# A change to a kernel

A Trainium2 kernel in raw Bass. Each change is traced through the code before it is run; then its result is given, and at the end why.

## The inputs

From the reference program:

~~~python
D_MODEL = 1024
BATCH = 1
SEQ = 1024
DEPTH = 1
DEC_BATCH = 8
DEC_SEQ = 4
PAST_LEN = 1024
PAGE_SIZE = 128
PLE_DIM = 256
GROUP_W = D_MODEL // 4
CONV_W = 3
POOL_WINDOWS = (2, 4, 8, 16)
POOL_GW = GROUP_W // len(POOL_WINDOWS)
POOL_BUF = max(POOL_WINDOWS) - 1
DSA_HEADS = 4
DSA_HD = GROUP_W // DSA_HEADS
IDX_HEADS = 8
IDX_HD = 64
IDX_SCALE = IDX_HEADS ** -0.5 * IDX_HD ** -0.5
TOPK_MAX = 256
DIFF_HEADS = 4
DIFF_VD = GROUP_W // DIFF_HEADS
DIFF_QD = DIFF_VD // 2
D_FF = 2816
Q_BLOCK = 128
EPS = 1e-6
SPLIT_SIZES = (GROUP_W, GROUP_W, GROUP_W,
               GROUP_W,
               DSA_HEADS * DSA_HD, DSA_HD, DSA_HD,
               IDX_HEADS * IDX_HD, IDX_HEADS, IDX_HD,
               DIFF_HEADS * 2 * DIFF_QD, DIFF_HEADS * 2 * DIFF_QD, DIFF_HEADS * DIFF_VD)
D_IN = sum(SPLIT_SIZES)
kernel_name = 'hymba_style_hybrid_decode_step'
~~~

The reference program's inputs, by name, type and shape:

~~~text
x_prompt: float32 [1, 1024, 1024]
x_sample: float32 [8, 4, 1024]
state_conv_a: float32 [1, 8, 2, 256]
state_pool: float32 [1, 8, 15, 256]
state_ffn: float32 [1, 8, 2, 2816]
cache_c_k: float32 [80, 1, 128, 64]
cache_c_v: float32 [80, 1, 128, 64]
cache_c_idx: float32 [80, 1, 128, 64]
cache_d_k: float32 [80, 1, 128, 4, 64]
cache_d_v: float32 [80, 1, 128, 4, 64]
page_table: int32 [8, 8]
p_prompt: float32 [1, 1, 1024, 256]
p_sample: float32 [1, 8, 4, 256]
norm_mix: float32 [1, 1024]
w_in: float32 [1, 1024, 2760]
conv_a: float32 [1, 3, 256]
pool_maps: float32 [1, 4, 64, 64]
pool_scale: float32 [1, 256]
diff_lambda: float32 [1, 4, 32]
diff_subln: float32 [1, 64]
w_out: float32 [1, 1024, 1024]
norm_ffn: float32 [1, 1024]
w_gate: float32 [1, 1024, 2816]
w_up: float32 [1, 1024, 2816]
conv_ffn: float32 [1, 3, 2816]
w_down: float32 [1, 2816, 1024]
norm_ple: float32 [1, 1024]
w_ple_gate: float32 [1, 1024, 1024]
w_ple: float32 [1, 256, 1024]
norm_final: float32 [1024]
~~~

## The kernel

This version passes the check below. Parts that the changes do not touch are left out, as marked.

~~~python
import math
from contextlib import ExitStack
import numpy as np
import concourse.bass as bass
from concourse import mybir
P = 128
D = 1024
KC = D // P
SEQ, DB, DT = 1024, 8, 4
NS = DB * DT
NT = SEQ + NS
QT = SEQ // P
PAST, PAGE = 1024, 128
NPG = PAST // PAGE
NK = PAST + NS
# ... lines 16 to 19 left out
HD = 64
# ... lines 21 to 30 left out
NBP = SEQ - NA
CB = NB // 2
# ... lines 33 to 40 left out
GB, PV, CQ, DQ = 0, 2, 4, 6
KC2, DK, GC, GH, CV, DV, KI2, QI = 0, 1, 3, 5, 5, 3, 7, 8
NZS = 12
TILES = list(range(TA, QT))
SC_AT = {i: sum((j + 1) * P for j in TILES if j < i) for i in TILES}
# ... lines 46 to 56 left out
FSPLIT = 12
# ... lines 58 to 63 left out
    at, out = 0, {}
# ... lines 65 to 75 left out
def ff_block(kind, f, half=0):
# ... lines 77 to 90 left out
    for kind in ("g", "u"):
# ... lines 92 to 122 left out
FIRST_Q = {q[4]: n for n, q in reversed(list(enumerate(QUANTA)))}
PROMPT = ("diff", "dsa")
ITEMS = [("none", 0, 0)] * 2
for kind in PROMPT:
# ... lines 127 to 149 left out
NU_A = 4
# ... lines 151 to 154 left out
        place = 4 * (u // 2) + u % 2
    else:
        v = u - NU_A
        place = 4 * (IDX_STEP + v // 6) + (0, 0, 1, 1, 2, 3)[v % 6]
# ... lines 159 to 165 left out
    for place, w in places:
# ... lines 167 to 204 left out
    kind, f, c = QUANTA[n][:3]
    last = limit(n + 2)
    if kind in ("pb", "out", "d"):
# ... lines 208 to 210 left out
        last = min(last, limit(down))
        at = put(FREE_AT, min(DONE[gate] + 1, limit(gate + 2)), gate)
        at = put(CONV_AT, min(at + 1, last), f)
        at = put(TANH_AT, min(at + 1, last), f)
        tanh_at = at
        at = put(MUL_AT, min(max(at, DONE[n] + 1), last), f)
# ... lines 217 to 220 left out
for s in range(NZ + 2, NFIRST):
    if s in SKIPPED:
        continue
    first = limit(FIRST_Q[s])
    at = put(HI_AT, min(DONE[LAST_Q[s - 3]] + 2, first), s)
# ... lines 226 to 272 left out
page_places(IDX_PAGES_AT, [(b, g) for g in range(NPG) for b in range(DB)], 4 * PROJ_END, 4 * SIDX_STEP - 4)
for j in range(DB // 2):
    own = [(j, b, g) for b in range(2) for g in range(NPG)]
    page_places(KEYS_AT, own, 4 * SDIFF[j - 1] + 1 if j else 4 * B_FIRST - 2, 4 * SDIFF[j] - 2)
    page_places(VALUES_AT, own, 4 * SDIFF[j - 1] + 10 if j else 4 * B_FIRST - 2, 4 * SDIFF[j] + 6)
for j in range(DB // 2):
    page_places(DSA_PAGES_AT, [(j, b, g) for b in range(2) for g in range(NPG)],
# ... lines 280 to 300 stand in the diff
    u16, bf16 = mybir.dt.uint16, mybir.dt.bfloat16
    ALU, ACT, AX = mybir.AluOpType, mybir.ActivationFunctionType, mybir.AxisListType
    with ExitStack() as ctx:
        def sb(name, shape, dt=f32):
            return ctx.enter_context(nc.sbuf_tensor(name, shape, dt))
        def sem(name):
            return ctx.enter_context(nc.semaphore(name))
        AT_H = 0
        AT_XA = AT_H + KC * NT
        AT_XB = AT_XA + 2 * KC * NA
        AT_Z = AT_XB + 2 * KC * NB
        AT_W = AT_Z + NZS * NT
        AT_TN = AT_W + 6 * KC * P
        AT_TOK = AT_TN + 2720
# ... lines 315 to 317 left out
        def at(name, shape, word, dt=f32):
# ... lines 319 to 323 left out
        H = at("H", [P, KC, NT], AT_H)
# ... lines 325 to 328 left out
        Z = at("Z", [P, NZS, NT], AT_Z)
# ... lines 330 to 333 left out
        dtok, ctok = at("dtok", [P, QT + 1, 256], AT_TOK), at("ctok", [P, QT + 1, 72], AT_TOK + (QT + 1) * 256)
# ... lines 335 to 339 left out
        SC = at("SC", [P, SC_N], AT_XB)
# ... lines 341 to 344 left out
        JUNK = AT_XB + SC_N + 2 * SEQ + 6 * NA
        junk_b = at("junk_b", [P, NK], JUNK, u16)
        act_junk, ones_b = at("act_junk", [P, NK], JUNK + NK // 2, bf16), at("ones_b", [P, NK], JUNK + NK // 2, u16)
        od, osqs, omean, orstd = (at(name, [P, 64], JUNK + NK + 64 * a) for a, name in enumerate(("od", "osqs", "omean", "orstd")))
# ... lines 349 to 352 left out
        so_rows = at("so_rows", [P, 256], AT_XA + KC * NA + NPG * 256)
        qcz, qdz = at("qcz", [P, DB // 2, 32], AT_Z + KI2 * NT + 4096), at("qdz", [P, 2, DB, 32], AT_Z + KI2 * NT + 4224)
        so = at("so", [P, DB, 64], AT_Z + KI2 * NT + 4736)
        ge_a, gv_a = at("ge_a", [P, 2, NA + 2], AT_TN), at("gv_a", [P, 2, NA + 2], AT_TN + 2 * NA + 8)
        T1_b = at("T1_b", [P, NK], AT_TN + 4 * NA + 16, u16)
        ot, yt = at("ot", [P, 256], AT_TN + 2208), at("yt", [P, 256], AT_TN + 2464)
# ... lines 359 to 383 left out
        wcol, wcp = tiny[:, 0:2], tiny[:, 42:58]
# ... lines 385 to 392 left out
        eps = sb("eps", [P, 1])
        neghalf = sb("neghalf", [P, QT])
        subln = sb("subln", [P, 1])
        ps8 = ctx.enter_context(nc.psum_tensor("ps", [P, 8, 512], f32))
        spill = nc.dram_tensor("score_spill", (P, SC_N), f32, kind="Internal").ap()
        def c_(name, rows=P):
            at, n = CONST[name]
            return cst[0:rows, at:at + n]
        def early_(name, rows=P):
            at, n = EARLY[name]
            return early[0:rows, at:at + n]
        def p_(name):
            at, n = PARAM[name]
# ... lines 406 to 411 stand in the diff
        part_a, part_b = slice(0, NA), slice(NA, NT)
        class Chain:
            def __init__(self, eng, name):
# ... lines 415 to 441 left out
        def split_hi(act, slot, load_no):
            act.wait_ge(w_raw[slot], 16 * load_no)
            nc.scalar.activation(wh[:, slot], wr[:, slot], ACT.Copy).then_inc(w_hi, 1)
        def hi_of(act, s):
            split_hi(act, s % 3, s // 3 + 1)
        def split_lo(dve, s, slot):
            dve.wait_ge(w_hi, split_no(s) + 1)
            nc.vector.tensor_tensor(wl[:, slot], wr[:, slot], wh[:, slot].bitcast(f32), ALU.subtract).then_inc(w_lo, 1)
        def lo_of(dve, s):
            split_lo(dve, s, s % 3)
        def load_block(sp, block, slot):
            src = d["weights"][block] if type(block) is int else d["weights"][bass.ds(block, 1)].rearrange("o p k m -> p (o k) m")
            sp.dma_start(wr[:, slot], src).then_inc(w_raw[slot], 16)
        def three(t, w_at, x_at, k):
            return ((wh, wl, wh)[t])[:, w_at, k], (x_at[0], x_at[0], x_at[1])[t]
        class Norm:
# ... lines 458 to 470 left out
            def square(self, act, k):
                if k >= 3:
                    self.until(act, self.sum, k - 2)
                nc.scalar.activation(self.rows[0 if k == 0 else 1 + k % 2], self.src(k), ACT.Square).then_inc(self.sq, 1)
            def add(self, dve, k):
# ... lines 476 to 478 left out
                nc.vector.tensor_tensor(self.rows[0], self.rows[0], self.rows[1 + k % 2], ALU.add).then_inc(self.sum, 1)
# ... lines 480 to 484 left out
            def act_stat(self, act):
                self.until(act, self.stat, 1)
                last = nc.scalar.activation(stats[:, 0:self.full], self.sums[:, 0:self.full], ACT.Identity, bias=eps[:, :], scale=1.0 / D)
                if self.rest:
                    last = nc.scalar.activation(stats[0:NS, QT:QT + 1], self.sums[0:NS, self.full:self.full + 1], ACT.Identity,
                                                bias=eps[0:NS, :], scale=1.0 / D)
# ... lines 491 to 504 left out
                    last = nc.vector.tensor_scalar(diag_s[:, :], c_("ident", NS)[:, 0:NS], stats[0:NS, 10 + QT:11 + QT], None, ALU.mult)
# ... lines 506 to 519 left out
            def act_hi(self, act, k):
                self.until(act, self.xn, k + 1)
                nc.scalar.activation(self.split[0][:, k], self.rows[1 + k % 2], ACT.Copy).then_inc(self.hi, 1)
# ... lines 523 to 553 left out
        tr_mm, use_cp, pv_mm = sem("transposed"), sem("transposes_copied"), sem("values_product")
        ss_ready, head_rstd, yt_ready, o_read = sem("head_squares"), sem("head_rstd"), sem("tile_output"), sem("tile_read")
# ... lines 556 to 567 left out
        def real(n):
            return sum(item[0] != "none" for item in ITEMS[:max(n, 0)])
        def maps_of(n):
            return {"none": 0, "dsa": 1}.get(ITEMS[n][0], 2)
        def unit(n, m=0):
# ... lines 573 to 578 stand in the diff
            return n < A_END
        def logits(n, m=0):
            return (Pb_a if in_a(n) else Pb_b)[:, 2 if m else n % 2]
        def probs_t(n):
            return (PT_a if in_a(n) else PT_b)[:, n % 2]
# ... lines 584 to 591 left out
        def gate_up_a(f):
            slot = f % 8 if f < FSPLIT else low_slot(f)
# ... lines 594 to 596 left out
        def gate_up_split(f, high):
            slot = low_slot(f) + 2 * high
# ... lines 599 to 603 left out
        def pe_quantum(pe, n, j):
# ... lines 605 to 626 left out
            if kind == "d" and f >= QUADS:
                cols = slice(0, NA)
                chunk_no = FSPLIT + 2 * (f - QUADS) + k
                w, x = three(t, s % 3, (gate_up_split(chunk_no, True), gate_up_split(chunk_no, False)), 4 * k + c % 4)
            elif kind in ("g", "u") and f >= FSPLIT:
                cols = slice(0, NA)
                w, x = three(t, s % 3, (xl_a[:, k], xh_a[:, k]), k)
            elif kind == "d":
                cols = slice(0, NA)
                rows = 8 // count
                w, x = wr[:, s % 3, rows * j + c % rows], gate_up_a(4 * f + j)
            elif kind in ("g", "u"):
                cols = slice(0, NA)
                w, x = wr[:, s % 3, j], x_a[:, j]
            elif kind == "pb":
                cols = slice(0, CB)
                w, x = three(t, s % 3, (xh_b[:, k, c * CB:(c + 1) * CB], xl_b[:, k, c * CB:(c + 1) * CB]), k)
            else:
                cols = slice(0, NA)
# ... lines 646 to 666 left out
        def act_evacuate(act, n):
# ... lines 668 to 670 left out
            cols, w = (part_a, NA) if kind == "pa" else (slice(NA + c * CB, NA + (c + 1) * CB), CB)
            src = bank(6 + n % 2)[:, 0:w]
# ... lines 673 to 697 left out
        def act_free(act, place):
            for n in FREE_AT.get(place, ()):
# ... lines 700 to 702 left out
                if kind == "g":
# ... lines 704 to 706 left out
                    nc.scalar.activation(ge_a[:, f % 2, 2:2 + NA], bank(6 + n % 2)[:, 0:NA], ACT.Copy).then_inc(ag_cp, 1)
# ... lines 708 to 739 left out
        def dve_free(dve, link, place):
            for n in FREE_AT.get(place, ()):
                kind, f, c = QUANTA[n][:3]
                if kind == "out":
# ... lines 744 to 746 left out
                    nc.vector.tensor_tensor(H[:, f, part_a], H[:, f, part_a], bank(6 + n % 2)[:, 0:NA], ALU.add).then_inc(h_out_a, 1)
                if kind == "d":
# ... lines 749 to 751 left out
                    nc.vector.tensor_tensor(H[:, c, part_a], H[:, c, part_a], bank(6 + n % 2)[:, 0:NA], ALU.add).then_inc(h_ffn_a, 1)
# ... lines 753 to 796 left out
        def dve_conv(dve, link, c, second):
            cols, w = (part_b, NBP) if second else (part_a, NA)
            first = cols.start
# ... lines 800 to 824 left out
            nc.vector.tensor_tensor(H[:, GB + c, first:first + w], H[:, GB + c, first:first + w], T[:, 0:w], ALU.mult).then_inc(conv_done, 1)
# ... lines 826 to 828 left out
        def dve_pool(dve, link, c, second):
            cols, w = (part_b, NBP) if second else (part_a, NA)
            first = cols.start
# ... lines 832 to 873 left out
                double(E, A, 8)
                link(finish(0, A, 8))
                last = finish(1, E, 16)
# ... lines 877 to 885 stand in the diff
            if kind == "v":
                t = use[1]
# ... lines 888 to 908 stand in the diff
            act.wait_ge(tr_mm, TR_OF[use] + 1)
# ... lines 910 to 925 stand in the diff
            src = relu_a if u < NU_A else relu_b
            dst = SC_a[:, a:a + w] if u < NU_A else SC[:, SC_AT[i] + a:SC_AT[i] + a + w]
            return src[:, u % 2, :, 0:w], dst
# ... lines 929 to 941 left out
        def act_idx_unit(act, u):
# ... lines 943 to 949 left out
            nc.scalar.activation(idx_cols(u)[0], ps8[:, b:b + 2, 0:w], ACT.Relu, scale=IDX_SCALE).then_inc(idx_relu, 1)
        def dve_idx_unit(dve, link, u):
            i, a, w, p = UNITS[u]
            r, dst = idx_cols(u)
            diag = a + w == (i + 1) * P
            dve.wait_ge(idx_relu, u + 1)
            if u == 0:
                dve.wait_ge(use_cp, USE_OF["v", 2] + 1)
# ... lines 958 to 983 left out
        def dve_wsel(dve, link):
            dve.wait_ge(use_cp, USE_OF[("wcol",)] + 1)
            for g in range(2):
                link(nc.vector.tensor_tensor_reduce(out=small[:, 20:28], in0=wcp[:, 8 * g:8 * g + 8], in1=early_("hsel"), scale=1.0,
                                                    scalar=0.0, op0=ALU.mult, op1=ALU.add, accum_out=wcol[:, g:g + 1]))
                nc.vector.tensor_scalar(wsel[:, g], early_(f"sel{g}"), wcol[:, g:g + 1], None, ALU.mult).then_inc(wsel_set, 1)
        def pe_sidx(pe):
            for odd in range(2):
                pe.wait_ge(k_in[odd], 16 * NPG * DB // 2)
# ... lines 993 to 1016 left out
        def dve_sscore(dve):
# ... lines 1018 to 1020 left out
            nc.vector.tensor_tensor(SC[0:NS, SC_S + PAST:SC_N], bank(5)[0:NS, 128:128 + NS], c_("newmask", NS), ALU.add).then_inc(sscored, 1)
# ... lines 1022 to 1195 left out
            nc.vector.tensor_scalar(subln[:, :], p_("subln"), 1.0 - LAM_INIT, None, ALU.mult)
# ... lines 1197 to 1209 left out
        def pe_logits(pe, n):
# ... lines 1211 to 1234 left out
            elif kind == "sdiff":
                pe.wait_ge(copied, 2)
                pe.wait_ge(dk_in, 16 * 2 * NPG * (i + 1))
# ... lines 1238 to 1247 left out
            else:
                pe.wait_ge(c_in[i % 2], 16 * 4 * NPG * (i // 2 + 1))
                for m in range(2):
                    for half in range(1 if m else 2):
                        w = NS if m else 512
                        at = PAST * m + 512 * half
                        dst = flat(u + m)[0:32, half * 512:half * 512 + w]
                        keys = Z[:, KC2, SEQ:NT] if m else dsa_keys(i)[:, 512 * half:512 * half + 512]
                        nc.tensor.matmul(dst, qcz[:, i], keys, start=True, stop=False)
                        last = nc.tensor.matmul(dst, c_("rep", NS)[:, 32 * i:32 * i + 32], SC[0:NS, SC_S + at:SC_S + at + w],
                                                start=False, stop=True)
                    last.then_inc(qk_mm, 1)
        def pe_outputs(pe, n):
# ... lines 1261 to 1291 stand in the diff
            kind, i, h = ITEMS[n]
            if c >= chunks(n):
                return
# ... lines 1295 to 1324 stand in the diff
            for u in UNITS_AT.get(place, ()):
                pe_idx_unit(pe, u)
            if n == SIDX_STEP and p == 0:
# ... lines 1328 to 1332 left out
            if place == NORM_AT + 2:
                pe.wait_ge(o_read, 2 * TA)
# ... lines 1335 to 1341 left out
            if p == 2:
                for use in MISC_AT.get(n, ()):
                    pe_misc(pe, use)
                if n:
                    pe_transposes(pe, n - 1, 0)
            if p == 3 and n:
# ... lines 1348 to 1353 stand in the diff
                return
            act.wait_ge(neg_max, real(n) + 1)
            prompt = kind in PROMPT
            rows, S = (P, (i + 1) * P) if prompt else (sample_rows(kind), NK)
            for m in range(maps_of(n) if prompt else 1):
                col = 2 * (n % 2) + m
                p = logits(n, m)[0:rows, 0:S]
                last = nc.scalar.activation(p, p, ACT.Exp, bias=nm[0:rows, col:col + 1], scale=SCALE[kind], accum_out=sm[0:rows, col:col + 1])
            last.then_inc(exp_done, 1)
        def act_sample(act, n):
            kind, i, h = ITEMS[n]
            if kind not in ("sdiff", "sdsa"):
# ... lines 1366 to 1374 stand in the diff
            last.then_inc(use_cp, 1)
        def act_sample_back(act, n):
# ... lines 1377 to 1383 stand in the diff
            kind, i, h = ITEMS[n]
# ... lines 1385 to 1391 stand in the diff
            if c >= chunks(n):
                return
# ... lines 1394 to 1411 stand in the diff
            for h in range(4):
                half = slice(HD * (h % 2), HD * (h % 2) + HD)
                for par in range(2):
                    last = nc.scalar.activation(qcz[HD * par:HD * par + HD, :, par * 16 + h * 4:par * 16 + h * 4 + 4],
                                                samples(H[half, CQ + h // 2])[:, par:DB:2], ACT.Copy)
# ... lines 1417 to 1423 left out
        def act_mix_a(act):
            act.wait_ge(use_cp, USE_OF["y", A_END - 1] + 1)
            act.wait_ge(use_cp, 1 + max(USE_OF["maps", c, 2] for c in range(2)))
            act.wait_ge(wsel_set, 2)
            act.wait_ge(conv_done, 4)
            for k in range(KC):
                nc.scalar.activation(xh_a[:, k], H[:, k, part_a], ACT.Copy).then_inc(y_hi_a, 1)
        def dve_mix_a(dve):
            for k in range(KC):
                dve.wait_ge(y_hi_a, k + 1)
                nc.vector.tensor_tensor(xl_a[:, k], H[:, k, part_a], xh_a[:, k].bitcast(f32), ALU.subtract).then_inc(y_lo_a, 1)
# ... lines 1435 to 1476 left out
        def dve_maxima(dve, link, n):
# ... lines 1478 to 1481 left out
            if chunks(n - 2):
                dve.wait_ge(tr_mm, TR_OF["tr", n - 2, chunks(n - 2) - 1] + 1)
            if real(n):
                dve.wait_ge(combined, real(n))
            for m in range(maps_of(n)):
                u = unit(n, m)
                dve.wait_ge(qk_mm, u + 1)
                src, top = flat(u), mx[:, c + m:c + m + 1]
# ... lines 1490 to 1511 left out
        def dve_finish(dve, link, n):
# ... lines 1513 to 1525 left out
            else:
# ... lines 1527 to 1531 left out
                nc.vector.tensor_scalar(logits(n)[0:rows, 0:NK], logits(n)[0:rows, 0:NK], k, None, ALU.mult).then_inc(combined, 1)
        def dve_tile(dve, link, n):
            if not ends_tile(n):
                return
            kind, i, h = ITEMS[n]
            tile = tile_no(n)
            dve.wait_ge(pv_mm, real(n) + 1)
            dve.wait_ge(combined, real(n) + 1)
            if tile:
# ... lines 1541 to 1547 stand in the diff
                nc.vector.tensor_tensor(heads(ot[:, :]), o, inverse, ALU.mult).then_inc(o_read, 1)
                dve.wait_ge(o_read, tile + 1)
                link(nc.vector.tensor_tensor(yt[:, :], ot[:, :], ot[:, :], ALU.mult))
                link(nc.vector.tensor_reduce(rs4[:, 8:12], heads(yt[:, :]), AX.X, ALU.add))
                nc.vector.tensor_scalar(rs4[:, 12:16], rs4[:, 8:12], 1.0 / HD, EPS, ALU.mult, ALU.add).then_inc(ss_ready, 1)
                dve.wait_ge(head_rstd, diff_tiles(n) + 1)
                nc.vector.tensor_tensor(heads(yt[:, :]), heads(ot[:, :]), rs4[:, 16:20].unsqueeze(2).to_broadcast([P, 4, HD]),
                                        ALU.mult).then_inc(yt_ready, 1)
            else:
                nc.vector.tensor_tensor(heads(ot[:, :]), o, inverse, ALU.mult).then_inc(o_read, 1)
                dve.wait_ge(o_read, tile + 1)
                nc.vector.tensor_copy(yt[:, :], ot[:, :]).then_inc(yt_ready, 1)
        def dve_sdiff_sum(dve, chain):
            last = max(n for n, item in enumerate(ITEMS) if item[0] == "sdiff")
            dve.wait_ge(use_cp, USE_OF["sot", last] + 1)
# ... lines 1563 to 1569 left out
            nc.vector.tensor_tensor(osqs[:, :], od[:, :], od[:, :], ALU.mult).then_inc(dsq, 1)
        def pool_sdiff(pool):
            pool.wait_ge(use_cp, USE_OF[("dsum",)] + 1)
            nc.gpsimd.tensor_tensor(orstd[:, :], omean[:, :], neghalf[:, 0:1].to_broadcast([P, 64]), ALU.pow).then_inc(drstd, 1)
        def dve_sdiff_out(dve):
            dve.wait_ge(drstd, 1)
            for c in range(2):
                nc.vector.scalar_tensor_tensor(H[:, DQ + c, SEQ:NT], od[:, 32 * c:32 * c + 32], subln[:, :],
                                               orstd[:, 32 * c:32 * c + 32], ALU.mult, ALU.mult).then_inc(dy, 1)
        SDIFF_OUT = SDIFF_TAIL + 8
        def dve_mixers(dve, chain, place):
            link = chain.link
            n, p = divmod(place, 4)
            for u in UNITS_AT.get(place, ()):
                dve_idx_unit(dve, link, u)
# ... lines 1585 to 1592 stand in the diff
                if n in CONVB_STEP:
                    dve_conv(dve, link, CONVB_STEP[n], True)
                if n in POOLB_STEP:
                    dve_pool(dve, link, POOLB_STEP[n], True)
            if p == 1:
                dve_stage(dve, link, n, 1)
# ... lines 1599 to 1604 stand in the diff
                if n == B_FIRST:
                    dve.wait_ge(sidx_mm, 1)
                    nc.vector.memset(qcz[:, :, :], 0.0)
# ... lines 1608 to 1620 left out
            if place in (NORM_AT + 3, NORM_AT + 4):
                k = 4 * (place - NORM_AT - 3)
                for k in range(k, k + 4):
                    if k == 0:
                        norm_ffn_a.until(dve, norm_ffn_a.bcast, 1)
                    nc.vector.scalar_tensor_tensor(x_a[:, k], norm_ffn_a.src(k), norm_ffn_a.gain[:, k:k + 1], norm_ffn_a.factors,
                                                   ALU.mult, ALU.mult).then_inc(norm_ffn_a.xn, 1)
        STORES = [("c_k", Z[0:HD, KC2], "ka", 0), ("c_idx", Z[0:HD, KI2], "ka", 0), ("c_v", Z[0:HD, CV], "cv", 0)]
        STORES += [("d_v", Z[:, DV + j], "dv", j) for j in range(2)] + [("d_k", Z[:, DK + j], "dk", j) for j in range(2)]
        LAST_UNIT_AT = {max(p for p, us in UNITS_AT.items() if TILE_UNITS[i] - 1 in us): j for j, i in enumerate(TILES)}
        SEARCHED_AT = [4 * n + p for (n, p), s in B_STAGE_AT.items() if s == "found"][0]
        def pool_spill(pool, j):
            at, S, rows = arrays_b[j]
# ... lines 1634 to 1641 stand in the diff
                    pool.wait_ge(evac, NZ + 2 * PROJ.index((block_name, j)) + 2)
                    pool.dma_start(d[name][j] if name[0] == "d" else d[name], src).then_inc(outs_stored, 16)
            if place == 4 * MIX_STEP + 2:
                for k in range(KC):
                    pool.wait_ge(y_lo_a, k + 1)
                    pool.dma_start(H[:, k, part_a], d["xT"][k, :, part_a]).then_inc(x_again_a, 16)
# ... lines 1648 to 1746 left out
        def product_b(pe, first_bank, slot, ready=None):
            order = [(k, c) for k in range(KC) for c in range(2)] if ready else [(k, c) for c in range(2) for k in range(KC)]
            for k, c in order:
                if ready and c == 0:
                    ready(k)
                cols = slice(c * CB, (c + 1) * CB)
# ... lines 1753 to 1756 left out
        def act_mix_b(act):
            act.wait_ge(dy, 2)
            act.wait_ge(use_cp, len(USES))
            for k in range(KC):
                if k == 2:
                    hi_of(act, OB)
                nc.scalar.activation(xh_b[:, k], H[:, k, part_b], ACT.Copy).then_inc(y_hi_b, 1)
            hi_of(act, OB + 1)
        def dve_mix_b(dve):
            for k in range(KC):
# ... lines 1767 to 1770 left out
                nc.vector.tensor_tensor(xl_b[:, k], H[:, k, part_b], xh_b[:, k].bitcast(f32), ALU.subtract).then_inc(y_lo_b, 1)
# ... lines 1772 to 1882 left out
        def pe_gate_up(pe, g, s):
            for q in range(2):
                f, n, slot = 2 * g + q, gate_block(g, q, s), gate_slot(q, s)
                first = s == 0 and q == 0
# ... lines 1887 to 1901 left out
        def pe_down(pe, g, s):
# ... lines 1903 to 1905 left out
            for m in range(KC):
                if m % 4 == 0:
                    pe.wait_ge(w_lo, split_no(down_block(g, s)) + m // 4 + 1)
                slot = (down_slot(s) + m // 4) % 3
                for c in range(2):
# ... lines 1911 to 1913 left out
                    for q in range(2):
                        cols = slice(c * CB, (c + 1) * CB)
# ... lines 1916 to 1920 left out
        def act_gate_up(act, g, s):
            for q in range(2):
                f, slot = 2 * g + q, gate_slot(q, s)
# ... lines 1924 to 1943 left out
        def act_down(act, g, s):
            slot = down_slot(s)
# ... lines 1946 to 1949 left out
        def dve_gate_up(dve, chain, g, s):
            link = chain.link
            for q in range(2):
                f, n, slot = 2 * g + q, gate_block(g, q, s), gate_slot(q, s)
# ... lines 1954 to 1983 left out
        def dve_down(dve, g, s):
            for m in range(KC):
# ... lines 1986 to 1989 left out
                for c in range(2):
# ... lines 1991 to 1994 left out
                    cols = H[:, m, NA + c * CB:NA + (c + 1) * CB]
# ... lines 1996 to 2077 left out
        def pe_ple_b(pe):
            pe.wait_ge(p_lo, 4)
            norm_ple_b.until(pe, norm_ple_b.std, 1)
            for m in range(KC):
# ... lines 2082 to 2084 left out
                for c in range(2):
# ... lines 2086 to 2088 left out
                    for q in range(2):
                        cols = slice(c * CB, (c + 1) * CB)
# ... lines 2091 to 2128 left out
        def act_tail(act):
            for m in range(KC):
# ... lines 2131 to 2138 left out
                if m == 2:
                    act.wait_ge(pb_in, 32)
                    for k in range(2):
                        nc.scalar.activation(ph_b[:, k], praw_b[:, k], ACT.Copy).then_inc(p_hi, 1)
            for m in range(KC):
                for c in range(2):
                    v = 2 * m + c
                    act.wait_ge(ple_mm, KC + v + 1)
                    nc.scalar.activation(PP_b[:, m, c * CB:(c + 1) * CB], bank(2 + v % 4)[:, 0:CB], ACT.Copy).then_inc(ple_cp, 1)
# ... lines 2148 to 2171 left out
        def dve_gate_a(dve, link, m):
# ... lines 2173 to 2175 left out
            nc.vector.tensor_tensor(H[:, m, part_a], H[:, m, part_a], SG_a[:, m % 2], ALU.add).then_inc(h_ple_a, 1)
        def dve_tail(dve, link):
# ... lines 2178 to 2196 left out
            for m in range(KC):
# ... lines 2198 to 2201 left out
                nc.vector.tensor_tensor(H[:, m, part_b], H[:, m, part_b], SG_b[:, m % 2], ALU.add).then_inc(h_ple, 1)
# ... lines 2203 to 2219 left out
        def _(sp):
            for k in range(KC):
                sp.dma_start(H[:, k, part_a], d["xT"][k, :, part_a]).then_inc(x_loaded[k // 2], 16)
            for n in range(3):
                load_block(sp, n, n)
            for k in range(KC):
                sp.dma_start(H[:, k, part_b], d["xT"][k, :, part_b]).then_inc(xb_loaded[k // 2], 16)
# ... lines 2227 to 2234 left out
        def _(pool):
# ... lines 2236 to 2248 left out
            for k in range(KC):
                pool.wait_ge(y_lo_b, k + 1)
                pool.dma_start(H[:, k, part_b], d["xT"][k, :, part_b]).then_inc(x_again_b[k // 4], 16)
# ... lines 2252 to 2262 left out
        def _(act):
# ... lines 2264 to 2273 left out
                    hi_of(act, 2)
            act_first_projection(act)
            for place in range(NPOS):
# ... lines 2277 to 2282 stand in the diff
            act_tail(act)
        @block.vector
        def _(dve):
            nc.vector.memset(eps[:, :], EPS)
# ... lines 2287 to 2312 left out
        def _(pe):
            pe.wait_ge(ones_set, 1)
            norm_a.pe_sums(pe)
            norm_a.pe_bcast(pe)
            pe_first_projection(pe)
# ... lines 2318 to 2323 stand in the diff
def weight_blocks(w_in, w_out, w_gate, w_up, w_down, w_ple, w_ple_gate):
    def rows(w):
        return w.reshape(KC, P, P).transpose(1, 0, 2)
    out = []
    for name, j in PROJ:
        w = np.concatenate([w_in[:, a:a + n] for a, n in COLS_OF[name](j)], axis=1)
        out.append(rows(np.pad(w, ((0, 0), (0, P - w.shape[1])))))
# ... lines 2331 to 2351 left out
        at, n = CONST[name]
# ... lines 2353 to 2381 left out
def early_constants(i):
    c = np.zeros((P, EARLY_N), np.float32)
    def put(name, a):
        at, n = EARLY[name]
# ... lines 2386 to 2392 left out
    maps = np.zeros((P, 2, P), np.float32)
# ... lines 2394 to 2404 left out
        at, n = PARAM[name]
# ... lines 2406 to 2413 left out
    put("subln", np.tile(i["diff_subln"][0], 2)[:, None])
# ... lines 2415 to 2466 left out
~~~

## The check

Each version is built for the chip and then run in the instruction-level simulator with its race detector on. The run must end, and the outputs must be finite and agree with the reference within bounds. A version can fail by a data race, a semaphore race, a deadlock, NaN or inf, wrong values, a read of memory that it has not written, or a refusal by the build. The simulator fills memory that was never written with NaN and refuses most reads of bytes that still belong to an earlier tile.

## Change 1, to the kernel above

~~~diff
--- before.py
+++ after.py
@@ -280,21 +280,31 @@
                 4 * (SDSA[j - 2] if j >= 2 else SDIFF[-1]) + 10, 4 * SDSA[j] - 3)
 def chunks(n):
     kind, i, h = ITEMS[n]
-    return {"none": 0, "sdiff": 2, "sdsa": 1}.get(kind, (i + 4) // 4)
+    return {"none": 0, "sdiff": 2, "sdsa": 1}.get(kind, 1 if i < 4 else 2 if i < 6 else 3)
+def blocks(n, c):
+    i = ITEMS[n][1]
+    return range(*((0, min(4, i + 1)), (4, min(6, i + 1)), (6, i + 1))[c])
 def ends_tile(n):
     return 0 <= n < NN and ITEMS[n][0] in PROMPT and ITEMS[n][2] == 3
-USES = []
+USES, USES_BEFORE = [], {}
 for n in range(NN):
+    USES_BEFORE[n - 2] = len(USES)
     if n >= 2 and ITEMS[n - 2][0] in ("sdiff", "sdsa"):
         USES.append(("so", n - 2))
     if ends_tile(n - 4):
         USES.append(("y", n - 4))
     USES += MISC_AT.get(n, [])
     if n >= 1:
-        USES += [("tr", n - 1, c) for c in range(chunks(n - 1))]
+        USES += [("tr", n - 1, c) for c in range(min(2, chunks(n - 1)))]
     if n >= 2 and ITEMS[n - 2][0] == "sdiff":
         USES.append(("sot", n - 2))
+    if n >= 1 and chunks(n - 1) == 3:
+        USES.append(("tr", n - 1, 2))
 USE_OF = {use: k for k, use in enumerate(USES)}
+def narrow(use):
+    return use[0] in ("so", "y", "wcol", "dsum") or use[0] == "tr" and use[2] == 1
+BEFORE = {use: max((j for j in range(k) if narrow(USES[j]) == narrow(use)), default=-1) for k, use in enumerate(USES)}
+NARROW_BEFORE = {n: sum(1 for use in USES[:k] if narrow(use)) and 1 + max(j for j in range(k) if narrow(USES[j])) for n, k in USES_BEFORE.items()}
 TR_OF = {use: sum(a[0] != "so" for a in USES[:k]) for k, use in enumerate(USES)}
 def build(nc, d):
     f32, f32r, i32 = mybir.dt.float32, mybir.dt.float32r, mybir.dt.int32
@@ -406,6 +416,8 @@
             return par[:, at:at + n]
         def bank(j):
             return ps8[:, j]
+        def use_at(use):
+            return ps8[:, 5, 256:512] if narrow(use) else ps8[:, 4]
         def flat(u, rows=slice(0, P)):
             return ps8[rows, 2 * (u % 2):2 * (u % 2) + 2].rearrange("p a b -> p (a b)")
         samples = lambda a: a[:, SEQ:NT].rearrange("p (b t) -> p b t", t=DT)
@@ -573,6 +585,9 @@
             return sum(maps_of(a) for a in range(n)) + m
         def tile_no(n):
             return sum(item[0] in PROMPT for item in ITEMS[:n]) // 4
+        def tiles_before(use):
+            k = USE_OF[use]
+            return tile_no(1 + max(n for n, first in USES_BEFORE.items() if first <= k))
         def diff_tiles(n):
             return sum(item[0] == "diff" for item in ITEMS[:n]) // 4
         def in_a(n):
@@ -877,9 +892,11 @@
             last.then_inc(pool_done, 1)
             dve.wait_ge(pool_done, 2 * second + c + 1)
         def pe_use(pe, use):
-            k = USE_OF[use]
-            if k:
-                pe.wait_ge(use_cp, k)
+            if BEFORE[use] >= 0:
+                pe.wait_ge(use_cp, BEFORE[use] + 1)
+            read = tiles_before(use) if narrow(use) else 0
+            if read:
+                pe.wait_ge(o_read, read)
         def pe_misc(pe, use):
             pe_use(pe, use)
             kind = use[0]
@@ -888,21 +905,21 @@
                 w, cols = (P, slice(t * P, t * P + P)) if t < QT else (NS, slice(SEQ, NT))
                 pe.wait_ge(evac, NZ if t < TA else NZ + 2 * PROJ.index(("dv", 1)) + 2)
                 for j, slot in enumerate((DV, DV + 1, CV)):
-                    last = nc.tensor.transpose(bank(4)[0:w, j * P:(j + 1) * P], Z[:, slot, cols], c_("ident"))
+                    last = nc.tensor.transpose(use_at(use)[0:w, j * P:(j + 1) * P], Z[:, slot, cols], c_("ident"))
             if kind == "maps":
                 c, half = use[1:]
                 pe.wait_ge(s_early, 16)
                 pe.wait_ge(pool_done, c + 1 if half == 0 else c + 3)
                 cols = part_a if half == 0 else slice(NA + (half - 1) * CB, NA + half * CB)
                 w = cols.stop - cols.start
-                last = nc.tensor.matmul(bank(4)[:, 0:w], early_("maps")[:, c * P:(c + 1) * P], H[:, PV + c, cols], start=True, stop=True)
+                last = nc.tensor.matmul(use_at(use)[:, 0:w], early_("maps")[:, c * P:(c + 1) * P], H[:, PV + c, cols], start=True, stop=True)
             if kind == "wcol":
                 pe.wait_ge(s_early, 16)
                 for g in range(2):
-                    last = nc.tensor.matmul(bank(4)[:, 8 * g:8 * g + 8], early_(f"e{g}", NS), ctok[0:NS, QT, HD:HD + 8], start=True, stop=True)
+                    last = nc.tensor.matmul(use_at(use)[:, 8 * g:8 * g + 8], early_(f"e{g}", NS), ctok[0:NS, QT, HD:HD + 8], start=True, stop=True)
             if kind == "dsum":
                 pe.wait_ge(dsq, 1)
-                last = nc.tensor.matmul(bank(4)[:, 0:64], c_("headones"), osqs[:, :], start=True, stop=True)
+                last = nc.tensor.matmul(use_at(use)[:, 0:64], c_("headones"), osqs[:, :], start=True, stop=True)
             last.then_inc(tr_mm, 1)
         def act_misc(act, use):
             kind = use[0]
@@ -910,16 +927,16 @@
             if kind == "v":
                 t = use[1]
                 w = P if t < QT else NS
-                nc.scalar.activation(dtok[0:w, t], bank(4)[0:w, 0:256], ACT.Copy)
-                last = nc.scalar.activation(ctok[0:w, t], bank(4)[0:w, 256:328], ACT.Copy)
+                nc.scalar.activation(dtok[0:w, t], use_at(use)[0:w, 0:256], ACT.Copy)
+                last = nc.scalar.activation(ctok[0:w, t], use_at(use)[0:w, 256:328], ACT.Copy)
             if kind == "maps":
                 c, half = use[1:]
                 cols = part_a if half == 0 else slice(NA + (half - 1) * CB, NA + half * CB)
-                last = nc.scalar.activation(H[:, PV + c, cols], bank(4)[:, 0:cols.stop - cols.start], ACT.Copy, scale=p_("pool_scale")[:, c:c + 1])
+                last = nc.scalar.activation(H[:, PV + c, cols], use_at(use)[:, 0:cols.stop - cols.start], ACT.Copy, scale=p_("pool_scale")[:, c:c + 1])
             if kind == "wcol":
-                last = nc.scalar.activation(wcp, bank(4)[:, 0:16], ACT.Copy)
+                last = nc.scalar.activation(wcp, use_at(use)[:, 0:16], ACT.Copy)
             if kind == "dsum":
-                last = nc.scalar.activation(omean[:, :], bank(4)[:, 0:64], ACT.Identity, bias=eps[:, :], scale=1.0 / HD)
+                last = nc.scalar.activation(omean[:, :], use_at(use)[:, 0:64], ACT.Identity, bias=eps[:, :], scale=1.0 / HD)
             last.then_inc(use_cp, 1)
         def idx_cols(u):
             i, a, w, p = UNITS[u]
@@ -1261,31 +1278,36 @@
             kind, i, h = ITEMS[n]
             if kind == "none":
                 return
-            pe.wait_ge(use_cp, USE_OF["tr", n, chunks(n) - 1] + 1)
             pt = probs_t(n)
             if kind in PROMPT:
                 tile = tile_no(n)
                 if h == 0 and tile:
                     pe.wait_ge(o_read, tile)
+                if NARROW_BEFORE[n]:
+                    pe.wait_ge(use_cp, NARROW_BEFORE[n])
                 for b in range(i + 1):
+                    for c in range(chunks(n)):
+                        if b == blocks(n, c)[0]:
+                            pe.wait_ge(use_cp, USE_OF["tr", n, c] + 1)
                     v = dtok[:, b, HD * h:HD * h + HD] if kind == "diff" else ctok[:, b, 0:HD]
-                    at = 256 * (tile % 2) + HD * h
-                    last = nc.tensor.matmul(bank(5)[:, at:at + HD], pt[:, b * P:(b + 1) * P], v, start=b == 0, stop=b == i)
+                    last = nc.tensor.matmul(bank(5)[:, HD * h:HD * h + HD], pt[:, b * P:(b + 1) * P], v, start=b == 0, stop=b == i)
             else:
+                pe.wait_ge(use_cp, USE_OF["tr", n, chunks(n) - 1] + 1)
                 pe_use(pe, ("so", n))
+                so_at = use_at(("so", n))
                 if kind == "sdiff":
                     pe.wait_ge(dv_in, 16 * 2 * NPG * (i + 1))
                     for g in range(NPG + 1):
                         rows = P if g < NPG else NS
                         for b in range(2):
                             v = pair_values[b][:, g] if g < NPG else dtok[0:NS, QT, 0:256]
-                            last = nc.tensor.matmul(bank(4)[32 * b:32 * b + 32, 0:256], pt[0:rows, g * 64 + 32 * b:g * 64 + 32 * b + 32], v,
+                            last = nc.tensor.matmul(so_at[32 * b:32 * b + 32, 0:256], pt[0:rows, g * 64 + 32 * b:g * 64 + 32 * b + 32], v,
                                                     start=g == 0, stop=g == NPG)
                 for c in range(2 if kind == "sdsa" else 0):
                     for g in range(NPG + 1):
                         rows = P if g < NPG else NS
                         v = dsa_values(i, c)[:, g] if g < NPG else ctok[0:NS, QT, 0:HD]
-                        out, p = bank(4)[0:HD, c * 16:c * 16 + 16], pt[0:rows, g * 32 + c * 16:g * 32 + c * 16 + 16]
+                        out, p = so_at[0:HD, c * 16:c * 16 + 16], pt[0:rows, g * 32 + c * 16:g * 32 + c * 16 + 16]
                         last = nc.tensor.matmul(out, v, p, start=g == 0, stop=g == NPG)
             last.then_inc(pv_mm, 1)
         def pe_transposes(pe, n, c):
@@ -1295,30 +1317,31 @@
             if c == 0:
                 pe.wait_ge(combined, real(n) + 1)
             pe_use(pe, ("tr", n, c))
+            dst = use_at(("tr", n, c))
             if kind in PROMPT:
-                for b in range(4 * c, min(4 * c + 4, i + 1)):
-                    last = nc.tensor.transpose(bank(4)[:, (b % 4) * P:(b % 4 + 1) * P], logits(n)[:, b * P:(b + 1) * P], c_("ident"))
+                for at, b in enumerate(blocks(n, c)):
+                    last = nc.tensor.transpose(dst[:, at * P:(at + 1) * P], logits(n)[:, b * P:(b + 1) * P], c_("ident"))
             elif kind == "sdiff":
                 for g in (range(5, NPG + 1) if c else range(5)):
                     w = P if g < NPG else NS
-                    last = nc.tensor.transpose(bank(4)[0:w, (g - 5 * c) * 64:(g - 5 * c) * 64 + 64], logits(n)[0:64, g * P:g * P + w],
+                    last = nc.tensor.transpose(dst[0:w, (g - 5 * c) * 64:(g - 5 * c) * 64 + 64], logits(n)[0:64, g * P:g * P + w],
                                                c_("ident", 64)[:, 0:64])
             else:
                 for g in range(NPG + 1):
                     w = P if g < NPG else NS
-                    last = nc.tensor.transpose(bank(4)[0:w, g * 32:g * 32 + 32], logits(n)[0:32, g * P:g * P + w], c_("ident", 32)[:, 0:32])
+                    last = nc.tensor.transpose(dst[0:w, g * 32:g * 32 + 32], logits(n)[0:32, g * P:g * P + w], c_("ident", 32)[:, 0:32])
             last.then_inc(tr_mm, 1)
         def pe_sample_back(pe, n):
             pe_use(pe, ("sot", n))
             for c in range(2):
-                last = nc.tensor.transpose(bank(4)[:, 64 * c:64 * c + 64], so_rows[0:64, c * P:(c + 1) * P], c_("ident", 64)[:, 0:64])
+                last = nc.tensor.transpose(use_at(("sot", n))[:, 64 * c:64 * c + 64], so_rows[0:64, c * P:(c + 1) * P], c_("ident", 64)[:, 0:64])
             last.then_inc(tr_mm, 1)
         def pe_tile(pe, n):
             if ends_tile(n):
                 pe.wait_ge(yt_ready, tile_no(n) + 1)
                 pe_use(pe, ("y", n))
                 for j in range(2):
-                    last = nc.tensor.transpose(bank(4)[:, j * P:(j + 1) * P], yt[:, j * P:(j + 1) * P], c_("ident"))
+                    last = nc.tensor.transpose(use_at(("y", n))[:, j * P:(j + 1) * P], yt[:, j * P:(j + 1) * P], c_("ident"))
                 last.then_inc(tr_mm, 1)
         def pe_mixers(pe, place):
             n, p = divmod(place, 4)
@@ -1348,6 +1371,8 @@
                 pe_transposes(pe, n - 1, 1)
                 if n >= 2 and ITEMS[n - 2][0] == "sdiff":
                     pe_sample_back(pe, n - 2)
+        def third_chunk(n):
+            return n >= 1 and chunks(n - 1) == 3
         def act_exp(act, n):
             kind, i, h = ITEMS[n]
             if kind == "none":
@@ -1366,9 +1391,9 @@
                 return
             act.wait_ge(pv_mm, real(n) + 1)
             if kind == "sdiff":
-                last = nc.scalar.activation(so_rows[0:64, :], bank(4)[0:64, 0:256], ACT.Copy)
+                last = nc.scalar.activation(so_rows[0:64, :], use_at(("so", n))[0:64, 0:256], ACT.Copy)
             else:
-                o = bank(4)[0:HD, 0:32].rearrange("p (b h t) -> p h b t", b=2, h=4)
+                o = use_at(("so", n))[0:HD, 0:32].rearrange("p (b h t) -> p h b t", b=2, h=4)
                 for h in range(4):
                     half = slice(HD * (h % 2), HD * (h % 2) + HD)
                     last = nc.scalar.activation(samples(H[half, CQ + h // 2])[:, 2 * i:2 * i + 2], o[:, h], ACT.Copy)
@@ -1377,7 +1402,7 @@
             i = ITEMS[n][1]
             act.wait_ge(tr_mm, TR_OF["sot", n] + 1)
             nc.scalar.activation(so[:, 2 * i:2 * i + 2].rearrange("p b (c r) -> p c b r", c=2),
-                                 bank(4)[:, 0:128].rearrange("p (c b r) -> p c b r", c=2, b=2), ACT.Copy).then_inc(use_cp, 1)
+                                 use_at(("sot", n))[:, 0:128].rearrange("p (c b r) -> p c b r", c=2, b=2), ACT.Copy).then_inc(use_cp, 1)
         def act_tile(act, n):
             if not ends_tile(n):
                 return
@@ -1385,7 +1410,7 @@
             act.wait_ge(tr_mm, TR_OF["y", n] + 1)
             for j in range(2):
                 dst = H[:, (DQ if kind == "diff" else CQ) + j, i * P:(i + 1) * P]
-                last = nc.scalar.activation(dst, bank(4)[:, j * P:(j + 1) * P], ACT.Copy, scale=subln[:, :] if kind == "diff" else 1.0)
+                last = nc.scalar.activation(dst, use_at(("y", n))[:, j * P:(j + 1) * P], ACT.Copy, scale=subln[:, :] if kind == "diff" else 1.0)
             last.then_inc(use_cp, 1)
         def act_transposed(act, n, c):
             kind, i, h = ITEMS[n]
@@ -1394,18 +1419,18 @@
             act.wait_ge(tr_mm, TR_OF["tr", n, c] + 1)
             if c == 0 and real(n - 1):
                 act.wait_ge(pv_mm, real(n - 1))
-            pt = probs_t(n)
+            pt, src = probs_t(n), use_at(("tr", n, c))
             if kind in PROMPT:
-                w = min(4, i + 1 - 4 * c) * P
-                last = nc.scalar.activation(pt[:, 4 * c * P:4 * c * P + w], bank(4)[:, 0:w], ACT.Copy)
+                first, w = blocks(n, c)[0] * P, len(blocks(n, c)) * P
+                last = nc.scalar.activation(pt[:, first:first + w], src[:, 0:w], ACT.Copy)
             elif kind == "sdiff" and c == 0:
-                last = nc.scalar.activation(pt[:, 0:320], bank(4)[:, 0:320], ACT.Copy)
+                last = nc.scalar.activation(pt[:, 0:320], src[:, 0:320], ACT.Copy)
             elif kind == "sdiff":
-                nc.scalar.activation(pt[:, 320:512], bank(4)[:, 0:192], ACT.Copy)
-                last = nc.scalar.activation(pt[0:NS, 512:576], bank(4)[0:NS, 192:256], ACT.Copy)
+                nc.scalar.activation(pt[:, 320:512], src[:, 0:192], ACT.Copy)
+                last = nc.scalar.activation(pt[0:NS, 512:576], src[0:NS, 192:256], ACT.Copy)
             else:
-                nc.scalar.activation(pt[:, 0:NPG * 32], bank(4)[:, 0:NPG * 32], ACT.Copy)
-                last = nc.scalar.activation(pt[0:NS, NPG * 32:NPG * 32 + 32], bank(4)[0:NS, NPG * 32:NPG * 32 + 32], ACT.Copy)
+                nc.scalar.activation(pt[:, 0:NPG * 32], src[:, 0:NPG * 32], ACT.Copy)
+                last = nc.scalar.activation(pt[0:NS, NPG * 32:NPG * 32 + 32], src[0:NS, NPG * 32:NPG * 32 + 32], ACT.Copy)
             last.then_inc(use_cp, 1)
         def act_sample_copies(act):
             act.wait_ge(zeroed, 1)
@@ -1541,7 +1566,7 @@
                 before = max(k for k in range(n) if ends_tile(k))
                 dve.wait_ge(tr_mm, TR_OF["y", before] + 1)
             heads = lambda x: x.rearrange("p (h d) -> p h d", d=HD)
-            o = heads(bank(5)[:, 256 * (tile % 2):256 * (tile % 2) + 256])
+            o = heads(bank(5)[:, 0:256])
             a = 4 * (tile % 2)
             inverse = rs4[:, a:a + 4].unsqueeze(2).to_broadcast([P, 4, HD])
             if kind == "diff":
@@ -1585,8 +1610,6 @@
             if n == SIDX_STEP and p == 3:
                 dve_sscore(dve)
             if p == 0:
-                if n >= 3:
-                    dve_tile(dve, link, n - 3)
                 dve_maxima(dve, link, n)
                 if n == 1:
                     dve_lambda(dve, link)
@@ -1599,6 +1622,8 @@
                 if n == WCOL_STEP + 1:
                     dve_wsel(dve, link)
             if p == 2:
+                if n >= 2:
+                    dve_tile(dve, link, n - 2)
                 dve_stage(dve, link, n, 2)
                 if n == MIX_STEP:
                     dve_mix_a(dve)
@@ -1634,8 +1659,8 @@
             pool.dma_start(spill[0:rows, at:at + S], SC[0:rows, at:at + S]).then_inc((sc_saved if j < NTOP - 1 else ssc_saved)[0], 16)
         def pool_mixers(pool, place):
             n, p = divmod(place, 4)
-            if p == 0 and ends_tile(n - 3) and ITEMS[n - 3][0] == "diff":
-                pool.wait_ge(ss_ready, diff_tiles(n - 3) + 1)
+            if p == 2 and ends_tile(n - 2) and ITEMS[n - 2][0] == "diff":
+                pool.wait_ge(ss_ready, diff_tiles(n - 2) + 1)
                 nc.gpsimd.tensor_tensor(rs4[:, 16:20], rs4[:, 12:16], neghalf[:, 0:4], ALU.pow).then_inc(head_rstd, 1)
             for name, src, block_name, j in STORES:
                 if place == pos_after(block_name, j) + 1:
@@ -2277,6 +2302,8 @@
                 act_free(act, place)
                 act_mixers(act, place)
                 act_dense(act, place)
+                if place % 4 == 3 and third_chunk(place // 4):
+                    act_transposed(act, place // 4 - 1, 2)
             act_mix_b(act)
             act_out(act)
             groups(act, lambda g, s: act_gate_up(act, g, s), lambda g, s: act_down(act, g, s))
@@ -2318,6 +2345,8 @@
             for place in range(NPOS):
                 pe_mixers(pe, place)
                 pe_dense(pe, place)
+                if place % 4 == 3 and third_chunk(place // 4):
+                    pe_transposes(pe, place // 4 - 1, 2)
             pe_out(pe)
             groups(pe, lambda g, s: pe_gate_up(pe, g, s), lambda g, s: pe_down(pe, g, s))
             pe_tail(pe)
~~~

### Trace

**Step 1. Hunks in order.**
- `chunks`, `blocks`: prompt chunks become blocks 0-3, 4-5, 6-7.
- `USES`, `BEFORE`, `NARROW_BEFORE`, `USES_BEFORE`: third chunk is listed after `sot`; uses split into narrow and wide.
- `use_at`: narrow is bank 5 columns 256:512, wide is bank 4.
- `tiles_before`, `pe_use`: waits on `use_cp` and `o_read`.
- `pe_misc`, `act_misc`: address through `use_at`.
- `pe_transposes`, `pe_sample_back`, `pe_tile` and their ACT copies: `use_at`, `blocks`.
- `dve_tile`: reads columns 0:256, called at p 2 for n-2 instead of p 0 for n-3; the pool `pow` moves likewise.
- ACT and PE main loops: third chunk after dense work at p 3.

**Step 2. Widths.** Narrow holds 256 fp32. `y`: 2*128 = 256. `so`: 256 columns on 64 partitions for sdiff, 32 for sdsa. `wcol` 16, `dsum` 64. `tr` chunk 1 of a prompt: at most 2 blocks, 256. `tr` chunk 1 of sdiff: g 5..8, last at (8-5)*64 = 192 to 256. Wide: `v` reaches 328 read (384 written), sdiff chunk 0 320, sdsa 288, chunk 0 of a prompt 512. All fit in a 512-column bank.

**Step 3. Blocks.** i=3: range(0,4), one chunk. i=4: (0..3), (4). i=5: (0..3), (4,5). i=6: (0..3), (4,5), (6). i=7: last is (6,7). ACT copies `first = blocks[0]*P`, `w = len*P`: for i=6, c=2 this is 768:896. Every block is transposed and copied once, none is empty.

**Step 4. Do the orders of `USES`, PE and ACT agree?** `USES` has so, y, misc, tr 0, tr 1, sot, tr 2. PE p 2 does misc then tr 0; p 3 does tr 1, `pe_sample_back`, dense, then tr 2. ACT puts tr 2 after `act_dense` at p 3; its p 3 mixer body is left out, but old `USES` already had sot after tr 1. `TR_OF` counts entries other than `so`, so `TR_OF + 1` is the PE count. The orders match.

**Step 5. Reuse of the same region.** `BEFORE[use]` is the last earlier use of the same class, and `use_cp >= BEFORE+1` means ACT has copied it, since ACT alone increments `use_cp` in `USES` order. PE may now be one use ahead in the other bank; ACT still waits for the exact `tr_mm` count, and TensorE matmuls complete in program order. No different increment can meet these waits.

**Step 6. Bank 5 is shared by PE writes, ACT reads and DVE reads. Can they meet?** The Trainium skill's PSUM page says that different columns of one bank still collide. Prompt outputs of item n are issued in step n+2. `USES_BEFORE[n]` is the length at the start of step n+2, so `NARROW_BEFORE[n]` makes PE wait for the last narrow copy listed before that step. ACT is then finished with bank 5 before PE writes there. DVE reads only after `pv_mm`, thus also after that ACT copy.

**Step 7. Narrow writes against the DVE read.** A narrow use in step s has `tiles_before = tile_no(s-1)`, counting prompt items 0..s-2. If item s-2 ends tile 5 (counting from 0), the result is 6 and PE waits `o_read >= 6`; `dve_tile` increments once per tile. That covers tile s-2. Mid-tile, `tile_no` rounds down to finished tiles, and DVE does not read an unfinished tile. Could the slice start negative? Key -2 gives `ITEMS[:-1]`, but only for a narrow use in step 0; items 0 and 1 are "none" and the earliest narrow uses, `y` and `wcol`, come later. Empty steps resolve to the larger key, the right one.

**Step 8. Does a narrow `start=True` spoil a sum?** It clears bits of the whole bank, not data. Each head's group runs b=0..i in one `pe_outputs` without another PE instruction between, only waits, so no group is open when a narrow use comes. The two sdiff groups lie on partitions 0-31 and 32-63, different quadrants. The sdsa groups run one after another.

**Step 9. Removed double buffer.** Every tile now uses columns 0:256. The first head waits `o_read >= tile`, thus all earlier tiles are read. Middle heads write other 64-column ranges.

**Step 10. Can the new `o_read` wait deadlock?** In step s, PE runs outputs(s-2), misc at p 2, tr 1 at p 3. DVE reads tile s-2 at p 2, needing `pv_mm` and `combined` for that item, both from earlier work, and `tr_mm` of the `y` of the previous tile. That tile ended at least 4 items earlier, so its `y` is in step <= s-2. For diff, DVE waits `head_rstd`; pool performs it at p 2 after `ss_ready`, first in `pool_mixers`. `o_read` is incremented before `ss_ready`, so PE does not even need the pool. DVE index units at p 2 need PE units, which stand first in PE's place. No cycle appears in the printed lines.

**Step 11. `pe_outputs` reads of `PT` and values.** Waits come at b=0, 4, 6. `USE_OF["tr",n,c]+1` includes all earlier `v` copies. The sample branch keeps the last-chunk wait. Overwriting `PT[n%2]` waits `pv_mm >= real(n-1)`, which covers item n-2. `logits` reuse waits `TR_OF["tr", n-2, chunks-1]`, now naming chunk 2. These hold.

**Step 12. Tile scratch.** `yt` and `ot` are rewritten only after the previous `y` transpose through `tr_mm`. The halves of `rs4` still alternate with tile parity, and `rs4[:, 8:20]` remains ordered DVE, pool, DVE by the same semaphores.

**Step 13. Other users of bank 5.** `dve_sscore` reads `bank(5)[0:NS, 128:160]` at `SIDX_STEP` p 3, and `pe.wait_ge(o_read, 2 * TA)` at `NORM_AT + 2` suggests a norm in that bank. Does a narrow use fall there? `wcol` feeds `wsel`; `act_mix_a` waits for `wsel_set` and the last A `y`. The norm of the FFN follows those. `dve.wait_ge(sidx_mm, 1)` stands at `B_FIRST` p 2, so the sample index products come no later than that. B transposes begin at `B_FIRST + 1`, and narrow ones need i >= 4. A clash would need one of these left unordered against those users; the constants and the PE lines there are left out, so it remains the open risk, without a printed line showing a clash.

**Step 14. Build.** Slices stay in one bank, transposes are fp32 into PSUM, and `third_chunk` is defined before its calls. `USES_BEFORE` keys reach NN-3, the last item whose outputs fall in a step. No space is added.

**Step 15. Forecast.** No fault follows from the printed lines. The riskiest new access is PE's narrow transpose into bank 5 beside DVE's read of tile outputs; `pe.wait_ge(o_read, read)` closes it, and `NARROW_BEFORE` closes the reverse direction. What remains is the bank 5 overlap of step 13, which would be a data race. The version is expected to pass.

Verdict before the run: it passes the check (chance of passing: 68 in 100).

### Result

The version passed the check. It also gave the right result on a Trainium2 chip.

## Why change 1 passed

A near version failed with a data race:

~~~text
PsumBankConflict: PSUM bank conflict (core 0): DVE READ(ps) and the earlier Activation READ(ps) both use PSUM bank 5, partitions 0-31, and nothing orders them: the earlier instruction is Activation instruction #396 and engine DVE is only synchronized with Activation instructions through #394.
Prior Instruction I-5678 : ACT Activation out=[dt.float32@PT_b_75_set+1536:[[2048, 32], [1, 64]]] in=[dt.float32@ps_set+3008:[[4096, 32], [1, 64]], 0, 1, 0] func=ActivationFunctionType.Copy  update:S[transposes_copied]++1
[cut]
~~~

From that version to this one (the hunks that bear on the fault; one other is left out):

~~~diff
--- before.py
+++ after.py
@@ -287,6 +287,7 @@
 def ends_tile(n):
     return 0 <= n < NN and ITEMS[n][0] in PROMPT and ITEMS[n][2] == 3
-USES = []
+USES, USES_BEFORE = [], {}
 for n in range(NN):
+    USES_BEFORE[n - 2] = len(USES)
     if n >= 2 and ITEMS[n - 2][0] in ("sdiff", "sdsa"):
         USES.append(("so", n - 2))
@@ -304,4 +305,5 @@
     return use[0] in ("so", "y", "wcol", "dsum") or use[0] == "tr" and use[2] == 1
 BEFORE = {use: max((j for j in range(k) if narrow(USES[j]) == narrow(use)), default=-1) for k, use in enumerate(USES)}
+NARROW_BEFORE = {n: sum(1 for use in USES[:k] if narrow(use)) and 1 + max(j for j in range(k) if narrow(USES[j])) for n, k in USES_BEFORE.items()}
 TR_OF = {use: sum(a[0] != "so" for a in USES[:k]) for k, use in enumerate(USES)}
 def build(nc, d):
@@ -584,4 +586,7 @@
         def tile_no(n):
             return sum(item[0] in PROMPT for item in ITEMS[:n]) // 4
+        def tiles_before(use):
+            k = USE_OF[use]
+            return tile_no(1 + max(n for n, first in USES_BEFORE.items() if first <= k))
         def diff_tiles(n):
             return sum(item[0] == "diff" for item in ITEMS[:n]) // 4
@@ -890,4 +895,7 @@
             if BEFORE[use] >= 0:
                 pe.wait_ge(use_cp, BEFORE[use] + 1)
+            read = tiles_before(use) if narrow(use) else 0
+            if read:
+                pe.wait_ge(o_read, read)
         def pe_misc(pe, use):
             pe_use(pe, use)
@@ -1276,4 +1284,6 @@
                 if h == 0 and tile:
                     pe.wait_ge(o_read, tile)
+                if NARROW_BEFORE[n]:
+                    pe.wait_ge(use_cp, NARROW_BEFORE[n])
                 for b in range(i + 1):
                     for c in range(chunks(n)):
@@ -1601,6 +1611,4 @@
                 dve_sscore(dve)
             if p == 0:
-                if n >= 3:
-                    dve_tile(dve, link, n - 3)
                 dve_maxima(dve, link, n)
                 if n == 1:
@@ -1615,4 +1623,6 @@
                     dve_wsel(dve, link)
             if p == 2:
+                if n >= 2:
+                    dve_tile(dve, link, n - 2)
                 dve_stage(dve, link, n, 2)
                 if n == MIX_STEP:
~~~

The weak place is bank 5. It now holds both the prompt tile output (columns 0:256, read by DVE in `dve_tile`) and the narrow uses (256:512, read by ACT). The PSUM skill page and the message agree that disjoint columns do not help, and that two reads collide too.

The message's ACT instruction reads `ps_set+3008`, which is 2560 + 256 + 192, on 32 partitions. That is the last copy of chunk 1 of an sdiff item. The DVE read is likely `dve_tile` (the message does not name it). A tile ending at item m has its output product in step m+2. In that step PE also transposes item m+1 into the narrow half. Before, `dve_tile` ran at step m+3 p 0, with nothing ordering it against ACT's copy.

Now `pe.wait_ge(o_read, read)` holds each narrow use until the tile is read. In step m+2, `tiles_before` gives `tile_no(m+1)`, which counts item m. ACT waits for `tr_mm`, so its copy follows the DVE read. `dve_tile(dve, link, n - 2)` at p 2 places the read before that step's p 3 transpose; with the old place the new wait would likely deadlock (not run).

In the other direction, `pe.wait_ge(use_cp, NARROW_BEFORE[n])` precedes b = 0, where the chunk 1 wait comes only at b = 4.

The trace in hindsight. The forecast was right. Step 7 decided it, with `tiles_before` recounted as items 0..s-2; steps 6 and 10 close the reverse direction and the new wait's cycle.

Step 13 is false in "narrow ones need i >= 4". Chunk 1 of every sdiff item is narrow too, through `use[2] == 1`, as step 2 itself had counted, and that is the very copy in the message. Step 13 also guessed "B transposes begin at `B_FIRST + 1`".

Steps 10 and 13 rest partly on left-out lines: where PE calls `pe_outputs`, and the sample-score and norm users of bank 5. The pass settles the bank 5 overlap of step 13 for the checker's run; the chip run gave right results.

To carry over. When a change moves one engine's reads into a PSUM bank that another engine also reads, check by bank rather than by column that each pair is ordered in both directions. Check also that a wait added for this is met by work placed before it in every engine's queue.
